# A change to a kernel

A Trainium2 kernel in Tile. Each change is traced through the code before it is run; then its result is given, and at the end why.

## The inputs

From the reference program:

~~~python
D_MODEL = 1024
BATCH = 1
SEQ = 256
DEPTH = 2
D_FF = 2816
DN_HEADS = 4
DN_HEAD_DIM = 128
DN_KEY_DIM = DN_HEADS * DN_HEAD_DIM
DN_VAL_DIM = DN_HEADS * DN_HEAD_DIM
DN_CONV = 4
DN_CHUNK = 64
CV_CHANNELS = 512
CV_KERNEL = 31
MLA_HEADS = 4
MLA_Q_LORA = 384
MLA_KV_LORA = 256
MLA_NOPE = 128
MLA_ROPE = 64
MLA_V = 128
ATTN_BLOCK = 128
ROPE_THETA = 10000.0
N_BRANCHES = 3
DEEPNORM_ALPHA = (2 * DEPTH) ** 0.25
DEEPNORM_BETA = (8 * DEPTH) ** -0.25
NORM_EPS = 1e-5
IN_SIZES = (DN_KEY_DIM, DN_KEY_DIM, DN_VAL_DIM, DN_VAL_DIM, DN_HEADS, DN_HEADS,
            2 * CV_CHANNELS, MLA_Q_LORA, MLA_KV_LORA, MLA_ROPE, N_BRANCHES * D_MODEL)
D_IN = sum(IN_SIZES)
DEPTH_2 = 1
D_MIX = D_MODEL
D_LRU = D_MIX // 2
D_ATTN = D_MIX - D_LRU
N_LRU_BLOCKS = 8
LRU_BLOCK = D_LRU // N_LRU_BLOCKS
CONV_WIDTH = 4
LRU_C = 8.0
N_HEADS = 8
HEAD_DIM = D_ATTN // N_HEADS
MOBA_BLOCK = 256
MOBA_TOPK = 3
Q_CHUNK = 32
REL_BUCKETS = 32
REL_MAX_DIST = 128
N_GROUPS = 4
EXPERTS_PER_GROUP = 8
def setup_inputs(seed=0):
    out = dict(first_inputs(seed))
    for name, value in second_inputs(seed + 1).items():
        if name != "x":
            out[name + "_2"] = value
    return out
def setup_inputs(seed=0):
    import zlib
    import numpy as np
    out = dict(_drawn_inputs(seed))
    spreads = {}
    factors = {'b_gate': 8.0,
     'dn_a_log': 3.704,
     'dn_norm_w': 27.286,
     'cv_glu_b': 8.0,
     'cv_dw_b': 8.0,
     'cv_ln_g': 8.0,
     'cv_ln_b': 8.0,
     'cv_b_pw2': 8.0,
     'mla_q_norm_w': 8.0,
     'mla_kv_norm_w': 8.0,
     'b_ada_2': 3.498,
     'conv_b_2': 6.182,
     'w_gate_a_2': 2.793,
     'b_gate_a_2': 55.992,
     'b_gate_x_2': 8.0,
     'norm_lru_g_2': 8.0,
     'norm_attn_g_2': 8.0,
     'ln1_b_2': 2.717,
     'b_router_group_2': 56.506,
     'b_router_expert_2': 54.953,
     'ln2_b_2': 2.76}
    for name, (base, spread) in spreads.items():
        noise = np.random.default_rng([zlib.crc32(name.encode()), seed]).standard_normal(out[name].shape)
        drawn = base * np.exp(spread * noise) if base else spread * noise
        out[name] = jnp.asarray(drawn.astype(out[name].dtype))
    for name, factor in factors.items():
        out[name] = (out[name] * factor).astype(out[name].dtype)
    return out
~~~

## The kernel

This version passes the check below. Parts that the changes do not touch are left out, as marked.

~~~python
import numpy as np
from contextlib import ExitStack
import concourse.bass as bass
import concourse.tile as tile
from concourse import mybir
F32 = mybir.dt.float32
F32R = mybir.dt.float32r
I32 = mybir.dt.int32
AF = mybir.ActivationFunctionType
OP = mybir.AluOpType
AX = mybir.AxisListType
PSUM = bass.MemoryType.PSUM
UNIT = 1024
# ... lines 14 to 29 left out
def rows(w, k):
# ... lines 31 to 38 left out
def a_units(lay, w, cols):
    nk = w.shape[0] // 128
    tiles = [[rows(w, k)[:, c:c + 128] for k in range(nk)] for c in cols]
    per = max(1, 8 // nk)
    for i in range(0, len(tiles), per):
        lay.add(sum(tiles[i:i + per], []))
def b_units(lay, w, c0, c1):
    nk, n = w.shape[0] // 128, c1 - c0
    per = UNIT // n
# ... lines 48 to 52 left out
    tiles = lambda c0, n: [c0 + 128 * i for i in range(n)]
# ... lines 54 to 94 left out
def conv_constants():
# ... lines 96 to 98 left out
    own = three(np.arange(128) + 30)
    before = np.zeros((128, 240))
# ... lines 101 to 128 left out
    lay.add([rows(router, k) for k in range(8)])
# ... lines 130 to 135 left out
    for _ in range(4):
# ... lines 137 to 156 left out
        self.tiles = tiles
# ... lines 158 to 161 left out
class K:
    def __init__(self, ctx, tc, ap):
        self.tc, self.nc, self.ap = tc, tc.nc, ap
        nc = self.nc
        P = lambda name, bufs, **k: ctx.enter_context(tc.tile_pool(name=name, bufs=bufs, **k))
        self.const = P("const", 1)
        self.raw_p = P("raw", 3)
        self.wh_p = P("wh", 6)
        self.wl_p = P("wl", 6)
# ... lines 171 to 173 left out
        self.bt = P("bt", 2)
# ... lines 175 to 183 left out
        self.ps = self.psums.enter_context(tc.tile_pool(name="ps", bufs=1, space=PSUM))
        self.next_unit = 0
# ... lines 186 to 194 left out
        nc.gpsimd.iota(self.down, pattern=[[-1, 32]], base=64, channel_multiplier=0,
                       allow_small_or_imprecise_dtypes=True)
        self.ones = self.const.tile([128, 1], F32, name="ones")
# ... lines 198 to 203 left out
    def mask(self, i):
# ... lines 205 to 209 left out
    def t1(self, name, dt=F32):
        return self.s1.tile([128, 256], dt, name=name, tag="s1")
    def sm(self, n, name):
        return self.tiny.tile([128, 16], F32, name=name, tag="tiny")[:, :n]
    def bank(self, tag):
        if tag == "acc":
            return self.sums.tile([128, 512], F32, name=tag)
        return self.ps.tile([128, 512], F32, name=tag, tag=tag, bufs=2)
    def unit(self, n=UNIT, where="w", times=None):
        nc, u = self.nc, self.next_unit
        self.next_unit += 1
        raw = self.raw_p.tile([128, UNIT], F32, name="raw")
# ... lines 222 to 231 left out
        if where == "w":
            wh = self.wh_p.tile([128, UNIT], F32R, name="wh")
            wl = self.wl_p.tile([128, UNIT], F32R, name="wl")
        elif where == "g":
            w = self.gt.tile([128, 2, UNIT], F32R, name="wg", tag="gate")
            wh, wl = w[:, 0], w[:, 1]
        else:
            wh, wl = (self.bt.tile([128, UNIT], F32R, name=n, tag=n) for n in ("bh", "bl"))
# ... lines 240 to 249 left out
    def mm3(self, out, a, b, start, stop, skip=False):
        nc = self.nc
        (ah, al), (bh, bl) = a, b
        nc.tensor.matmul(out, ah, bh, start=start, stop=False, skip_group_check=skip)
        nc.tensor.matmul(out, ah, bl, start=False, stop=False, skip_group_check=skip)
        return nc.tensor.matmul(out, al, bh, start=False, stop=stop, skip_group_check=skip)
# ... lines 256 to 258 left out
    def transposes(self, p, srcs):
        return [self.nc.tensor.transpose(p[:, 128 * j:128 * j + 128], s, self.ident) for j, s in enumerate(srcs)]
    def proj_a(self, xT, ncol, use, tag="gu", nk=8):
        for _ in self.gen_a(xT, ncol, use, tag, nk):
            pass
    def gen_a(self, xT, ncol, use, tag="gu", nk=8):
        xh, xl = xT
        per = max(1, 8 // nk)
        for c in range(0, ncol, 2):
            p = self.bank(tag).rearrange("p (j t) -> p j t", j=2)
            for j in range(2):
                if (c + j) % per == 0:
                    wh, wl = self.unit(min(per, ncol - c - j) * nk * 128)
# ... lines 272 to 277 left out
        for _ in self.gen_b(xT, n, use, tag, nk):
            pass
    def gen_b(self, xT, n, use, tag="gu", nk=8, where="w"):
        xh, xl = xT
        per = UNIT // n
        units = []
        for t in range(2):
            p = self.bank(tag)
            ts = slice(128 * t, 128 * t + 128)
            for k in range(nk):
                if t == 0 and k % per == 0:
                    units.append(self.unit(min(per, nk - k) * n, where[len(units) % len(where)]))
                wh, wl = units[k // per]
# ... lines 291 to 304 left out
        for _ in self.gen_out(xT, acc, nk, start, pat, times):
            pass
        return acc
    def gen_out(self, xT, acc, nk=8, start=False, pat="wwgwbwwg", times=None):
        xh, xl = xT
        units = [self.unit(where=pat[k], times=times) for k in range(nk)]
        for t in range(2):
# ... lines 312 to 314 left out
            for k in range(nk):
                wh, wl = units[k]
# ... lines 317 to 321 left out
    def ffn(self, xT, coef, part):
# ... lines 323 to 330 left out
        def gu(c, t, prev):
# ... lines 332 to 334 left out
            for d in range(8):
                if d == 4 and prev:
                    turn(*prev)
                wh, wl = units[c][d // 2]
# ... lines 339 to 354 left out
        def down(c, t):
# ... lines 356 to 358 left out
            for half in range(2):
                for k in range(2):
                    wh, wl = units[c][4 + k]
# ... lines 362 to 365 left out
        prev = None
        for u in seq + [(a, 0), (b, 0)]:
# ... lines 368 to 374 left out
            prev = u
        for _ in ada:
# ... lines 377 to 387 left out
        self.nc.sync.dma_start(t, bass.AP(tensor=src.tensor, offset=src.offset + row * n, ap=[[0, 128], [1, n]]))
        return t
    def rsqrt(self, out, in_, add, mul=1.0):
        nc, n = self.nc, in_.shape[-1]
        v = self.sm(n, "rsv")
        nc.vector.tensor_scalar(v, in_, mul, add, op0=OP.mult, op1=OP.add)
# ... lines 394 to 398 left out
        st = self.sm(12, "st").rearrange("p (a b) -> p a b", a=2)
# ... lines 400 to 429 left out
        for tr in self.turns:
# ... lines 431 to 439 left out
    def new_bT(self):
        return [self.bt.tile([128, 4, 256], F32R, name=n, tag=n) for n in ("bh", "bl")]
    def rope_tables(self):
# ... lines 443 to 445 left out
        nc.sync.dma_start(pos_i, bass.AP(tensor=src.tensor, offset=src.offset, ap=[[1, 128], [128, 2]]))
        pos = self.const.tile([128, 2], F32, name="pos")
# ... lines 448 to 450 left out
        nc.sync.dma_start(inv, bass.AP(tensor=src.tensor, offset=src.offset, ap=[[0, 128], [1, 32]]))
        self.cs = self.const.tile([128, 2, 2, 32], F32, name="cs")
# ... lines 453 to 479 left out
    def mixer1(self, l, xT, coef):
        nc = self.nc
        st = type("State", (), {})()
        st.l, st.xT = l, xT
        st.cols = self.const.tile([128, N_COLS], F32, name="cols", tag="cols", bufs=1)
        nc.sync.dma_start(st.cols, self.ap["mixcols"][l])
        st.row = self.bcast("mixrow", l, N_ROW, self.const, "row")
        st.half = self.const.tile([128, 28], F32, name="half", tag="half", bufs=1)
# ... lines 488 to 491 left out
        main, fill = self.delta(st), self.others(st)
        for _ in main:
            next(fill, None)
        for _ in fill:
# ... lines 496 to 508 left out
        self.proj_a(st.yT, 8, third, nk=4)
# ... lines 510 to 512 left out
        st.sml = []
        st.cq, st.ckv = self.new_bT(), self.new_bT()
# ... lines 515 to 550 left out
    def qkv(self, st):
        nc = self.nc
        st.ch = {}
        C = lambda i: st.cols[:, i:i + 1]
# ... lines 555 to 571 left out
    def delta(self, st):
# ... lines 573 to 619 left out
        st.scale_q = cq
        yield
        st.o = []
        S = None
        for t in range(2):
            ts = slice(128 * t, 128 * t + 128)
            c1 = lambda a, h: a[:, 4 * t + h:4 * t + h + 1]
            pg = self.bank("acc")
# ... lines 628 to 652 left out
            X, XT = self.ta("X"), self.ta("XT")
# ... lines 654 to 727 left out
        st.yT = self.new_bT()
# ... lines 729 to 745 left out
    def others(self, st):
        nc, xT, row = self.nc, st.xT, st.row
        C = lambda i: st.cols[:, i:i + 1]
# ... lines 749 to 819 left out
        st.gate = {}
        def gate(b):
            g = st.gate[b] = self.gt.tile([128, 8, 256], F32, name="gate", tag="gate")
# ... lines 823 to 828 left out
        for _ in conv():
# ... lines 830 to 834 left out
        def use_qr(t, p):
# ... lines 836 to 843 left out
            x1, x2 = r5[:, :, :32], r5[:, :, 32:]
# ... lines 845 to 856 left out
        yield from self.gen_b(st.cq, 256, use_qr, nk=3)
# ... lines 858 to 863 left out
        yield from self.gen_a(st.cq, 4, keep(qn), nk=3)
        yield from self.gen_a(st.ckv, 4, keep(kn), nk=2)
# ... lines 866 to 869 left out
        yield from self.gen_b(st.ckv, 512, use_v, nk=2)
# ... lines 871 to 881 left out
        yield from self.gen_a(oT, 8, first, nk=4)
# ... lines 883 to 888 left out
        yield from self.gen_a(ycT, 8, second, nk=4)
        st.z = []
# ... lines 891 to 898 left out
        yield from gate(0)
    def attention(self, st, qn, kn, vv, qrT, krT, oT, between):
        nc = self.nc
        sc = 192.0 ** -0.5
        neg = self.mask(M_NEG)
        for i in range(2):
# ... lines 905 to 907 left out
            qs = slice(128 * i, 128 * i + 128)
            m, nm, sums, rc = (self.sm(4, k) for k in ("mx", "nm", "sums", "rc"))
            banks = [self.bank("tr") for _ in range(nk)]
            P = [self.t2("P") for _ in range(nk)]
            sv, pv = [], []
            for h in range(4):
                s = banks[h * nk // 4][:, (h * w) % 512:(h * w) % 512 + w]
                sv.append(s)
                pv.append(P[h * nk // 4][:, (h * w) % 512:(h * w) % 512 + w])
# ... lines 917 to 919 left out
            for b, bk in enumerate(banks):
                v = bk.rearrange("p (h k) -> p h k", h=n)
                nc.vector.tensor_add(v[:, :, w - 128:], v[:, :, w - 128:], neg[:, None, :].to_broadcast([128, n, 128]))
                nc.vector.tensor_reduce(m[:, n * b:n * b + n], v, axis=AX.X, op=OP.max)
            nc.vector.tensor_scalar_mul(nm, m, -sc)
            for h in range(4):
                nc.scalar.activation(pv[h], sv[h], AF.Exp, scale=sc, bias=nm[:, h:h + 1], accum_out=sums[:, h:h + 1])
# ... lines 927 to 929 left out
            next(between, None)
            yield
            PT = []
            for kt in range(nk):
                pp = self.bank("tr")
                self.transposes(pp, [pv[h][:, 128 * kt:128 * kt + 128] for h in range(4)])
                t = self.t2("PT")
                nc.scalar.activation(t, pp, AF.Copy)
                PT.append(t)
            po = self.bank("tr")
            for h in range(4):
                hs = slice(128 * h, 128 * h + 128)
                for kt in range(nk):
                    nc.tensor.matmul(po[:, hs], vv[kt][:, hs], PT[kt][:, hs], start=kt == 0, stop=kt == nk - 1)
            self.split(oT[0][:, :, qs], oT[1][:, :, qs], po.rearrange("p (h q) -> p h q", h=4))
            next(between, None)
            yield
# ... lines 947 to 963 left out
    def ada(self, part):
# ... lines 965 to 967 left out
        if part == 3:
            cols = self.cols2 = self.const.tile([128, N_COLS2], F32, name="cols2", tag="cols", bufs=1)
# ... lines 970 to 976 left out
        c = [self.ta("c") for _ in range(2)]
        for k in range(2):
            nc.sync.dma_start(c[k], bass.AP(tensor=src.tensor, offset=src.offset + 512 * k, ap=[[0, 128], [1, 512]]))
            nc.scalar.activation(c[k], c[k], AF.Silu)
        for i in range(12):
            j = 12 * part + i
            for k in range(2):
                raw = self.ta("ada")
                nc.sync.dma_start(raw, self.ap["wada"][j][:, 512 * k:512 * k + 512])
                ins = nc.vector.scalar_tensor_tensor(raw, raw, 1.0, c[k], op0=OP.mult, op1=OP.mult,
                                                     accum_out=self.mod2[:, k, j:j + 1])
                self.after(ins, self.behind)
            if i % 4 != 2:
                yield
# ... lines 991 to 1000 left out
    def mod_rows(self, js, g=None):
        nc = self.nc
        if g is None:
            g = self.gt.tile([128, 8, 256], F32, name="mrow", tag="gate").rearrange("p a b -> p (a b)")
        out = []
        for n, j in enumerate(js):
            for half in range(2):
                p = self.bank("tr")
                for i in range(4):
                    col = self.mod[:, 8 * j + 4 * half + i:8 * j + 4 * half + i + 1]
                    nc.tensor.matmul(p[:, 128 * i:128 * i + 128], col.to_broadcast([128, 128]), self.ident,
                                     start=True, stop=True)
                nc.scalar.activation(g[:, 1024 * n + 512 * half:1024 * n + 512 * half + 512], p, AF.Copy)
            out.append(g[:, 1024 * n:1024 * n + 1024])
        return out
    def norm_mod(self, src, eps, gb, h, js, xT, rows=None, ready=None):
        nc = self.nc
        sc, sh = (self.mod[:, 8 * j:8 * j + 8] for j in js)
        if rows:
            rsc, rsh = self.mod_rows(js)
        kept = []
        def modulate(t, behind=None):
            for s, v in zip(half, kept[t]):
# ... lines 1024 to 1027 left out
        def lower(t, behind=None):
            for s, v in zip(half, kept[t]):
                ins = nc.gpsimd.tensor_tensor(out=rows[t][1][:, s], in0=v, in1=rows[t][0][:, s].bitcast(F32), op=OP.subtract)
                if behind:
                    self.after(ins, behind)
        def upper(t, behind=None):
            for s, v in zip(half, kept[t]):
                ins = nc.scalar.activation(rows[t][0][:, s], v, AF.Copy)
                if behind:
                    self.after(ins, behind)
        half = [slice(512 * k, 512 * k + 512) for k in range(2)]
        for t in range(2):
            if t and rows:
# ... lines 1041 to 1045 left out
            for s, xk, k in zip(half, x, range(2)):
                n = self.t2("n")
                nc.vector.scalar_tensor_tensor(n, xk, mu, gb[0][:, s], op0=OP.subtract, op1=OP.mult)
                nc.vector.scalar_tensor_tensor(h[t][:, s], n, rs, gb[1][:, s], op0=OP.mult, op1=OP.add,
                                               accum_out=s1[:, k:k + 1])
# ... lines 1051 to 1054 left out
            for s, k in zip(half, range(2)):
                nc.scalar.activation(jq, h[t][:, s], AF.Square, bias=w[:, 0:1], scale=1.0 / 32, accum_out=s2[:, k:k + 1])
# ... lines 1057 to 1059 left out
            ts = slice(128 * t, 128 * t + 128)
            vs = []
            whole = self.raw_p.tile([128, UNIT], F32, name="raw") if rows else None
            for s, k in zip(half, range(2)):
                v = whole[:, s] if rows else self.t2("v")
                nc.scalar.activation(v, h[t][:, s], AF.Identity, bias=w[:, 3:4], scale=w[:, 2:3])
                p = self.bank("tr")
# ... lines 1067 to 1079 left out
            if t and not rows:
                self.hold = [ends] * 2 + [None] * 2
            kept.append(vs)
            yield
        if not rows:
# ... lines 1085 to 1089 left out
    def mixer2(self, xT, h, ln):
        nc = self.nc
        cols = self.cols2
        C = lambda i: cols[:, i:i + 1]
# ... lines 1094 to 1096 left out
        def use_v(t, p):
            v = self.t2("vv")
            nc.scalar.activation(v, p, AF.Copy)
            vv.append(v)
        gv = self.gen_b(xT, 512, use_v, where="ppqq")
        next(gv)
        for g in (ln, gv):
            for _ in g:
                pass
        g1, = self.mod_rows((2,))
        bias = self.gt.tile([128, 8, 2, 128], F32, name="bias", tag="gate")
        nc.sync.dma_start(bias.rearrange("p a b c -> p (a b c)"), self.ap["relbias"])
        nc.vector.tensor_add(bias[:, :, 1], bias[:, :, 1], self.mask(M_NEG)[:, None, :].to_broadcast([128, 8, 128]))
        qT, kz = [], []
        def use_q(c, p):
            t = self.t2("qT")
            nc.scalar.activation(t, flat(p), AF.Copy)
            qT.extend([t[:, :256], t[:, 256:]])
        self.proj_a(xT, 4, use_q)
        def use_k(c, p):
            for j in range(2):
# ... lines 1118 to 1120 left out
                nc.scalar.activation(t[:64, :256], p[:64, j], AF.Copy)
                nc.scalar.activation(t[64:, 256:], p[64:, j], AF.Copy)
# ... lines 1123 to 1125 left out
        def use_x(c, p):
            o = self.t2("xc")
            for j in range(2):
                oj = o[:, 256 * j:256 * j + 256]
                w0 = D_CONV + 4 * (c + j)
                nc.vector.tensor_scalar(oj, p[:, j], C(w0 + 3), C(D_CB + c + j), op0=OP.mult, op1=OP.add)
                for s in (1, 2, 3):
                    nc.vector.scalar_tensor_tensor(oj[:, s:], p[:, j, :256 - s], C(w0 + 3 - s), oj[:, s:],
# ... lines 1134 to 1136 left out
        def gates():
            raw = self.raw_p.tile([128, UNIT], F32, name="raw")
            nc.sync.dma_start(raw, self.ap["wpk"][self.next_unit])
            self.next_unit += 1
            wg = [self.ta("wg") for _ in range(2)]
            for k in range(2):
                nc.scalar.activation(wg[k], raw[:, 512 * k:512 * k + 512], AF.Copy)
            for k, (lst, b0) in enumerate(((la, D_BA), (gi, D_BX))):
                for c in range(0, 4, 2):
                    p = self.bank("gu")
                    o = self.ta("rg")
                    for j in range(2):
                        js = slice(256 * j, 256 * j + 256)
                        nc.tensor.matmul(p[:, js], wg[k][:, 128 * (c + j):128 * (c + j) + 128], xc[c // 2][:, js],
                                         start=True, stop=True)
                        nc.scalar.activation(o[:, js], p[:, js], AF.Tanh, bias=hb[:, 4 * k + c + j:4 * k + c + j + 1], scale=0.5)
                        if k == 0:
                            nc.vector.tensor_scalar(o[:, js], o[:, js], 1.0, sp[:, c + j:c + j + 1], op0=OP.add, op1=OP.mult)
                    lst.append(o)
        hs = []
        def lru():
# ... lines 1158 to 1170 left out
            for i in range(2):
                nc.vector.tensor_mul(gi[i], gi[i], aa2[i])
                hl = self.ta("hl")
                for j in range(2):
                    js = slice(256 * j, 256 * j + 256)
# ... lines 1176 to 1180 left out
        def norms(sq, t, col):
            nc.tensor.matmul(pn[:, col:col + 1], sq, self.ones, start=True, stop=True)
            self.rsqrt(rs[:, col:col + 1], pn[:, col:col + 1], 1e-5, 1.0 / 512)
        def attention(i):
            nk = i + 1
            w = 128 * nk
            qs = slice(128 * i, 128 * i + 128)
            n = 4 // nk
            po = self.bank("acc").rearrange("p (c t) -> p c t", c=4)
            for hg in range(2):
                nm, sums, rc = self.sm(4, "nm"), self.sm(4, "sums"), self.sm(4, "rc")
                Ps, sv = [self.t2("P") for _ in range(nk)], []
                for b in range(nk):
                    bk = self.bank("tr")
# ... lines 1195 to 1201 left out
                    nc.vector.tensor_reduce(nm[:, n * b:n * b + n], v3(Ps[b]), axis=AX.X, op=OP.max, negate=True)
                for m in range(4):
                    Ph = Ps[m * nk // 4][:, (m * w) % 512:(m * w) % 512 + w]
                    nc.scalar.activation(Ph, Ph, AF.Exp, bias=nm[:, m:m + 1], accum_out=sums[:, m:m + 1])
# ... lines 1206 to 1209 left out
                yield
                PT = []
                for kt in range(nk):
                    pp = self.bank("tr")
                    self.transposes(pp, [sv[m][:, 128 * kt:128 * kt + 128] for m in range(4)])
                    t = self.t2("PT")
                    nc.scalar.activation(t, pp, AF.Copy)
                    PT.append(t)
                for m in range(4):
                    hh = 4 * hg + m
                    half = slice(64 * (m % 2), 64 * (m % 2) + 64)
                    for kt in range(nk):
                        nc.tensor.matmul(po[half, hh // 2], vv[kt][:, 64 * hh:64 * hh + 64],
                                         PT[kt][:, 128 * m:128 * m + 128], start=kt == 0, stop=kt == nk - 1)
            o = self.t2("oat")
            o4 = o.rearrange("p (c t) -> p c t", c=4)
            nc.scalar.activation(o, flat(po), AF.Copy)
# ... lines 1227 to 1233 left out
        def use_y(c, p):
# ... lines 1235 to 1238 left out
            self.gain(hs[i].rearrange("p (j t) -> p j t", j=2), c, D_NL, mT, slice(0, 256))
# ... lines 1240 to 1244 left out
        for g in (a0, x, a0, x, a0):
            next(g, None)
        gates()
        next(x, None)
        next(a1)
        lru()
        for g in (y, a1, y, a1, y):
            next(g, None)
# ... lines 1253 to 1258 left out
        def res(t, q):
            if q == 0:
                next(ga)
# ... lines 1262 to 1265 left out
                next(gl)
# ... lines 1267 to 1270 left out
    def gain(self, o, c, gcol, mT, ts):
        nc = self.nc
        for j in range(o.shape[1]):
            g = self.cols2[:, gcol + c + j:gcol + c + j + 1]
            nc.scalar.activation(mT[0][:, c + j, ts], o[:, j], AF.Copy, scale=g)
            nc.vector.scalar_tensor_tensor(mT[1][:, c + j, ts], o[:, j], g, mT[0][:, c + j, ts].bitcast(F32),
                                           op0=OP.mult, op1=OP.subtract)
    def cuts(self, tile):
        at = 0
        def cut(p, n):
            nonlocal at
# ... lines 1282 to 1284 left out
    def router(self, xT, late):
        nc, mo = self.nc, self.mo
# ... lines 1287 to 1298 left out
        raw = self.raw_p.tile([128, UNIT], F32, name="raw")
        nc.sync.dma_start(raw[:, :288], self.ap["wpk"][self.next_unit][:, :288])
        self.next_unit += 1
        wx = self.wh_p.tile([128, UNIT], F32R, name="wh")[:, :576].rearrange("p (k n) -> p k n", k=8)
        r3 = raw[:, :288].rearrange("p (k n) -> p k n", k=8)
        nc.scalar.activation(wx[:, :, :36], r3, AF.Copy)
        nc.vector.tensor_sub(wx[:, :, 36:], r3, wx[:, :, :36].bitcast(F32))
        p = self.bank("gu")[:72, :256]
# ... lines 1307 to 1309 left out
        lt = self.t1("lt")
        self.behind = nc.scalar.activation(lt[:72], p, AF.Identity, bias=rb[:72, :1])
        for _ in late:
            pass
        L = self.bank("tr")[:, :72].rearrange("p (t n) -> p t n", t=2)
# ... lines 1315 to 1318 left out
        def best(x, n):
            m, hot, place = new(1), new(n), new(1)
            nc.vector.tensor_reduce(m, x, axis=AX.X, op=OP.max)
            nc.vector.tensor_tensor(out=hot, in0=x, in1=wide(m, n), op=OP.is_equal)
            nc.vector.tensor_tensor(out=hot, in0=hot, in1=down[:, :, :n], op=OP.mult)
            nc.vector.tensor_reduce(place, hot, axis=AX.X, op=OP.max)
            nc.vector.tensor_tensor(out=hot, in0=hot, in1=wide(place, n), op=OP.is_equal)
            return m, hot
# ... lines 1327 to 1337 left out
        def weights():
            dg, gs, d, w1, w2, G, H = new(4), new(1), new(1), new(1), new(1), new(32), new(32)
            nc.vector.tensor_tensor(out=dg, in0=g4, in1=wide(mg, 4), op=OP.subtract)
            nc.scalar.activation(dg, dg, AF.Exp)
            nc.vector.tensor_reduce(gs, dg, axis=AX.X, op=OP.add)
            nc.vector.tensor_sub(d, m2, m1)
            nc.scalar.activation(d, d, AF.Exp)
            nc.vector.scalar_tensor_tensor(w1, d, 1.0, gs, op0=OP.add, op1=OP.mult)
            nc.vector.reciprocal(w1, w1)
            nc.vector.tensor_mul(w2, w1, d)
            nc.vector.tensor_tensor(out=G, in0=A, in1=wide(w1, 32), op=OP.mult)
            nc.vector.tensor_tensor(out=H, in0=B, in1=wide(w2, 32), op=OP.mult)
            nc.vector.tensor_add(G, G, H)
            gx = mo.tile([128, 2, 64], F32R, name="gx")
            self.split(gx[:, :, :32], gx[:, :, 32:], G)
            return gx
        return A, B, weights
    def moe(self, xT, rows, late, h):
        nc, tc = self.nc, self.tc
        self.stage.close()
        mo = self.mo = self.stage.enter_context(tc.tile_pool(name="mo", bufs=1))
        pool_ps = self.psums
        pool_ps.close()
        self.ps = pool_ps.enter_context(tc.tile_pool(name="ps1", bufs=1, space=PSUM))
        acc, g2 = self.opened
        own = self.gt.tile([128, 4, 512], F32, name="own", tag="gate")
        iota = own[:, 3]
        nc.gpsimd.iota(iota, pattern=[[1, 512]], base=0, channel_multiplier=0, allow_small_or_imprecise_dtypes=True)
        self.rw = own[:, 2]
        cut = self.cuts(own[:, 1])
        self.fold, ef, lo, one_f, S = cut(72, 36), cut(32, 32), cut(64, 4), cut(128, 32), cut(64, 32)
        cut = self.cuts(self.wl_p.tile([128, UNIT], F32R, name="wl"))
        before, ones, er, C, M, C2, act, before2, hot = (
            cut(p, n) for p, n in ((128, 128), (128, 128), (32, 32), (128, 66), (128, 128), (128, 128), (64, 4), (32, 64), (64, 128)))
        C, M, C2 = (a.rearrange("p (t e) -> p t e", t=2) for a in (C, M, C2))
        hot = hot.rearrange("p (c j) -> p c j", c=4)
        zeros = mo.tile([128, 128], F32R, name="zeros")
        nc.gpsimd.iota(ef, pattern=[[0, 32]], base=0, channel_multiplier=1, allow_small_or_imprecise_dtypes=True)
        nc.gpsimd.iota(lo, pattern=[[128, 4]], base=0, channel_multiplier=0, allow_small_or_imprecise_dtypes=True)
        nc.vector.tensor_sub(before, self.mask(M_UP), self.ident)
        nc.vector.tensor_scalar(ones, self.ident, 0.0, 1.0, op0=OP.mult, op1=OP.add)
        nc.vector.tensor_scalar_mul(zeros, self.ident, 0.0)
        nc.vector.memset(one_f, 1.0)
        nc.vector.tensor_copy(er, ef)
        nc.vector.tensor_scalar_mul(C[:, :, :1], self.ident[:, :2].unsqueeze(2), 0.0)
        A, B, weights = self.router(xT, late)
        dup = lambda a: a.unsqueeze(2).to_broadcast([128, 2, 2, 32])
        nc.vector.tensor_tensor(out=M.rearrange("p t (d e) -> p t d e", d=2)[:, :, 0], in0=A, in1=B, op=OP.add)
        nc.scalar.activation(M[:, :, 32:], M[:, :, :32].bitcast(F32), AF.Copy)
        for t in range(2):
            nc.vector.tensor_tensor_scan(C[:, t, 1:], one_f, M[:, t, :32].bitcast(F32), 0.0, op0=OP.mult, op1=OP.add)
        mm = nc.tensor.matmul
        pe = self.bank("gu")[:64, :4]
        for t in range(2):
            mm(pe[:, :2], M[:, t], ones[:, :2], start=t == 0, stop=t == 1)
# ... lines 1393 to 1405 stand in the diff
        nc.vector.tensor_scalar(t1, lo, 128.0, end, op0=OP.add, op1=OP.min)
        nc.vector.tensor_scalar_max(t2, lo, st)
        nc.vector.tensor_tensor(out=act, in0=t1, in1=t2, op=OP.is_gt)
        rank = self.bank("gu")
        nc.scalar.activation(before2.rearrange("p (a b) -> p a b", a=2), before[:32, None, :32].bitcast(F32).to_broadcast([32, 2, 32]), AF.Copy)
        mm(rank[:64, :4], before2, act[:32], start=True, stop=True)
        key = S[:, 16:20]
        nc.vector.scalar_tensor_tensor(key, act.bitcast(F32), 64.0, rank[:64, :4], op0=OP.mult, op1=OP.subtract)
        nc.vector.tensor_tensor(out=hot, in0=key.unsqueeze(2).to_broadcast([64, 4, 32]),
                                in1=self.down[:64, None, :].to_broadcast([64, 4, 32]), op=OP.is_equal)
        pl = self.bank("gu")[:32, :132]
        mm(pl[:, :128], er, hot[:32].rearrange("p c j -> p (c j)"), start=True, stop=True)
        mm(pl[:, 128:], ones[:32, :32], act[:32], start=True, stop=True)
        items = mo.tile([1, 8], I32, name="items")
        lists, count = pl[:1, :128].rearrange("p (c j) -> p c j", c=4), pl[:1, 128:]
        tmp = self.t1("list")
        R, n8 = tmp[:1, :136].rearrange("p (c j) -> p c j", c=4), tmp[:1, 136:144]
        six = self.t1("six")[:1, :128].rearrange("p (c j) -> p c j", c=4)
        nc.vector.tensor_scalar_mul(six, lists, 6.0)
        nc.vector.tensor_copy(items[:, 4:], six[:, :, 0])
        nc.vector.tensor_copy(items[:, :4], count)
        nc.vector.tensor_reduce(R[:, :, 33], six, axis=AX.X, op=OP.max)
        nc.vector.tensor_copy(n8[:, :4], count)
        nc.vector.tensor_copy(n8[:, 4:7], six[:, 1:, 0])
        nc.vector.tensor_scalar_add(n8[:, 7:], R[:, 3, 33:], 4.0)
        wide = lambda a: a.unsqueeze(2).to_broadcast([1, 4, 33])
        nc.vector.tensor_tensor(out=R[:, :, :33], in0=iota[:1, None, :33].to_broadcast([1, 4, 33]), in1=wide(n8[:, :4]),
                                op=OP.is_equal)
        nc.vector.tensor_tensor(out=R[:, :, :33], in0=R[:, :, :33], in1=wide(n8[:, 4:]), op=OP.mult)
        nc.vector.tensor_tensor(out=R[:, :, :32], in0=R[:, :, :32], in1=six, op=OP.add)
        table = mo.tile([1, 4, 34], I32, name="table")
        nc.vector.tensor_copy(table, R)
        pos = mo.tile([128, 2, 2], F32, name="pos")
        P = self.wl_p.tile([128, UNIT], F32R, name="wl").rearrange("p (t r) -> p t r", t=2)
# ... lines 1440 to 1507 stand in the diff
            return hh, hl
        def down(w, hT, y):
            for half in range(2):
                s = slice(512 * half, 512 * half + 512)
                for k in range(2):
                    ks = slice(128 * k, 128 * k + 128)
                    self.mm3(y[half], (hT[0][:, ks], hT[1][:, ks]), (w[k][0][:, s], w[k][1][:, s]), False, k == 1, True)
        def finish(c, y):
            yg = self.gt.tile([128, 2, 1024], F32, name="yg", tag="gate")[:, 0]
            for half in range(2):
                s = slice(512 * half, 512 * half + 512)
                nc.vector.tensor_mul(yg[:, s], y[half], g2[:, s])
            for t in range(2):
# ... lines 1521 to 1535 stand in the diff
                        with tc.issue_after(i.ins):
                            hT = turn()
                        if not j:
                            down(wd, hT, y)
# ... lines 1540 to 1547 stand in the diff
                finish(c - 1, y)
            sg = self.t1("sg")
            nc.scalar.activation(sg, g[:, :256], AF.Silu)
# ... lines 1551 to 1569 stand in the diff
                    nest.enter_context(tc.If(n > j))
                    prev, e = e, follow
                    follow = entry(flat, 34 * c + j + 1)
                    item(c, j, e, prev, follow, y)
        down(ahead, turn(), y)
        finish(3, y)
        return acc
    def opening(self, h):
        def ready(t):
            if t == 0:
                g2, = self.mod_rows((5,), self.const.tile([128, 1024], F32, name="g2", tag="cv", bufs=1))
                self.opened = self.acc_banks(), g2
            for t, half in (((0, 0), (0, 1), (1, 0)), ((1, 1),))[t]:
                ins = self.nc.tensor.matmul(self.opened[0][t][half], self.ident, h[t][:, 512 * half:512 * half + 512],
                                            start=True, stop=False, skip_group_check=True)
            return ins
        return ready
def body(ctx, tc, ap):
    k = K(ctx, tc, ap)
    nc = tc.nc
    xT = k.new_xT()
    for d in range(0, 8, 2):
        x2 = k.t2("x2").rearrange("p (a b) -> p a b", a=2)
        nc.scalar.dma_start(x2, ap["xT"][:, d:d + 2])
        k.split(xT[0][:, d:d + 2], xT[1][:, d:d + 2], x2)
    c1, e1 = 0.5 / ALPHA1, 1e-5 / (ALPHA1 * ALPHA1)
    for l in range(2):
        acc = k.ffn(xT, c1, 2 * l)
        xT = k.new_xT()
        k.layer_norm(acc, e1, "ln1", l, xT)
        acc = k.mixer1(l, xT, c1)
        xT = k.new_xT()
        k.layer_norm(acc, e1, "ln2", l, xT)
        acc = k.ffn(xT, c1, 2 * l + 1)
        if l == 0:
            xT = k.new_xT()
            k.layer_norm(acc, e1, "ln3", l, xT)
    hp = k.gt.tile([128, 2, 1024], F32, name="h", tag="gate")
    h = [hp[:, t] for t in range(2)]
    src = acc
# ... lines 1610 to 1612 left out
    next(ln)
    res = k.mixer2(xT, h, ln)
    xT = k.new_xT()
    rows = [[k.bt.tile([128, 1024], F32R, name=n, tag=n) for n in ("bh", "bl")] for _ in range(2)]
    late = k.norm_mod(res, e2, k.norm_rows("ln4", 0), h, (4, 3), xT, rows, k.opening(h))
    for _ in range(2):
        next(late)
    acc = k.moe(xT, rows, late, h)
    for t in range(2):
        k.norm_out(acc[t], e2, k.last_rows, t)
FIRST = ["w_in", "b_gate", "dn_conv_w", "dn_a_log", "dn_dt_bias", "dn_norm_w", "dn_w_o", "cv_glu_b", "cv_dw_w",
         "cv_dw_b", "cv_ln_g", "cv_ln_b", "cv_w_pw2", "cv_b_pw2", "mla_q_norm_w", "mla_w_uq", "mla_kv_norm_w",
         "mla_w_ukv", "mla_w_o", "w_out"]
def layout(I):
    lay = Layout()
    p2 = {n: I[n][0] for n in I if n.endswith("_2") and n not in ("c_2", "rel_bias_2")}
    per = [{n: I[n][l] for n in FIRST} for l in range(2)]
    for l in range(2):
        ffn_units(lay, I["ffn1_w_gate"][l], I["ffn1_w_up"][l], I["ffn1_w_down"][l])
        mixer_units(lay, per[l])
# ... lines 1633 to 1636 left out
    half = 32
    return {
        "wpk": lay.array(),
# ... lines 1640 to 1642 left out
        "inv_freq": (10000.0 ** (-np.arange(half) / half)).astype(np.float32),
# ... lines 1644 to 1647 left out
        "mixcols": np.stack([mixer_cols(p) for p in per]),
        "mixrow": np.stack([mixer_row(p) for p in per]),
# ... lines 1650 to 1657 left out
def kernel(**inputs):
# ... lines 1659 to 1661 left out
    arrays = layout({n: np.asarray(a) for n, a in inputs.items()})
    ap = {n: nc.dram_tensor(n, a.shape, mybir.dt.from_np(a.dtype), kind="ExternalInput").ap()
          for n, a in arrays.items()}
# ... lines 1665 to 1670 left out
~~~

## The check

Each version is built for the chip and then run in the instruction-level simulator with its race detector on. The run must end, and the outputs must be finite and agree with the reference within bounds. A version can fail by a data race, a semaphore race, a deadlock, NaN or inf, wrong values, a read of memory that it has not written, or a refusal by the build. The simulator fills memory that was never written with NaN and refuses most reads of bytes that still belong to an earlier tile. Tile gives a tile its slot at its first write; tiles of one tag take their slots in the order in which the code first writes them, while other ready work may be reordered; a deadlock over slots is found when the kernel is built.

## Change 1, to the kernel above

~~~diff
--- before.py
+++ after.py
@@ -1393,13 +1393,50 @@
         nc.scalar.activation(C2.rearrange("p t (d e) -> p t d e", d=2), C[:, :, None, :32].bitcast(F32).to_broadcast([128, 2, 2, 32]), AF.Copy)
         for t in range(2):
             mm(pe[:, 2:], C2[:, t], ones[:, :2], start=t == 0, stop=t == 1)
-        base = self.bank("tr")[:, :64].rearrange("p (t e) -> p t e", t=2)
+        base = self.bank("tr")[:, :96]
+        base = base, base[:, :64].rearrange("p (t e) -> p t e", t=2)
         for t in range(2):
-            mm(base[:, t], before, M[:, t, :32], start=True, stop=False)
+            mm(base[1][:, t], before, M[:, t, :32], start=True, stop=False)
             if t:
-                mm(base[:, t], ones, M[:, 0, :32], start=False, stop=False)
+                mm(base[1][:, t], ones, M[:, 0, :32], start=False, stop=False)
             for u in range(2):
-                mm(base[:, t], ones, C[:, u, :32], start=False, stop=u == 1)
+                mm(base[1][:, t], ones, C[:, u, :32], start=False, stop=u == 1)
+        upto = base[0][:1, 64:]
+        for t in range(2):
+            mm(upto, ones[:, :1], C[:, t, 1:], start=t == 0, stop=t == 1)
+        none = mo.tile([1, 34], F32, name="none")
+        nc.vector.scalar_tensor_tensor(none[:, :32], upto, 0.0, one_f[:1], op0=OP.is_equal, op1=OP.mult,
+                                       accum_out=none[:, 32:33])
+        opens = mo.tile([1, 1], I32, name="opens")
+        nc.vector.tensor_scalar_mul(opens, none[:, 32:33], 6.0)
+        u0 = self.next_unit
+        raws = 0
+        h = self.t1("h")
+        def load(e, q, edge=False):
+            nonlocal raws
+            if edge:
+                raw = mo.tile([128, UNIT], F32, name="raw", tag="edge", bufs=2)
+            else:
+                raws += 1
+                raw = self.raw_p.tile([128, UNIT], F32, name="raw") if raws % 5 < 3 else \
+                    mo.tile([128, UNIT], F32, name="raw", tag="raw", bufs=2)
+            nc.sync.dma_start(raw, self.ap["wpk"][bass.ds(e + (u0 + q), 1)].rearrange("a p f -> p (a f)"))
+            if q < 2:
+                wh, wl = ahead[q]
+            elif q < 4:
+                wh, wl = new_w()
+            else:
+                wh, wl = (self.bt.tile([128, UNIT], F32R, name=n, tag=n) for n in ("bh", "bl"))
+            nc.scalar.activation(wh, raw, AF.Copy)
+            nc.vector.tensor_sub(wl, raw, wh.bitcast(F32))
+            return wh, wl
+        new_w = lambda: (self.wh_p.tile([128, UNIT], F32R, name="wh"), self.wl_p.tile([128, UNIT], F32R, name="wl"))
+        ahead = [new_w() for _ in range(2)]
+        def entry(tile, i):
+            return nc.sync.value_load(tile[:1, i:i + 1], min_val=0, max_val=190)
+        e = entry(opens, 0)
+        for q in (0, 1):
+            load(e, q)
         st, end, t1, t2, act2 = S[:, 0:1], S[:, 1:2], S[:, 4:8], S[:, 8:12], S[:, 12:16]
         nc.vector.tensor_copy(st, pe[:, 2:3])
         nc.vector.tensor_add(end, st, pe[:, :1])
@@ -1440,68 +1477,59 @@
         jk = self.t1("jk")
         for t in range(2):
             for i, X in enumerate((A, B)):
-                nc.vector.scalar_tensor_tensor(jk[:, :32], base[:, t], 1.0, X[:, t], op0=OP.mult, op1=OP.mult,
+                nc.vector.scalar_tensor_tensor(jk[:, :32], base[1][:, t], 1.0, X[:, t], op0=OP.mult, op1=OP.mult,
                                                accum_out=pos[:, t, i:i + 1])
-            nc.vector.tensor_scalar(P[:, t], iota, pos[:, t, 0:1], None, op0=OP.is_equal)
-            nc.vector.scalar_tensor_tensor(P[:, t], iota, pos[:, t, 1:2], P[:, t].bitcast(F32), op0=OP.is_equal, op1=OP.add)
-        xs = [mo.tile([128, 8, 512], F32R, name="xs%d" % i) for i in range(2)]
-        for d in range(8):
-            ds = slice(128 * d, 128 * d + 128)
-            for i in range(2):
-                p = self.bank("gu" if i else "tr")
-                for t in range(2):
-                    mm(p, rows[t][i][:, ds], P[:, t], start=t == 0, stop=t == 1)
-                if i == 0:
-                    nc.scalar.activation(xs[i][:, d], p, AF.Copy)
-                else:
-                    nc.vector.tensor_copy(xs[i][:, d], p)
-        gx = weights()
-        own = own[:64]
-        pg = self.bank("gu")[:64]
-        for t in range(2):
-            mm(pg, gx[:, t], P[:, t], start=t == 0, stop=t == 1)
-        nc.vector.tensor_scalar(own[:, 0], iota[:64], st, None, op0=OP.is_ge)
-        nc.vector.scalar_tensor_tensor(own[:, 0], iota[:64], end, own[:, 0], op0=OP.is_lt, op1=OP.mult)
-        mine = self.wh_p.tile([128, UNIT], F32R, name="wh")[:64]
-        nc.vector.tensor_mul(mine[:, :512], own[:, 0], pg)
-        pi = self.bank("tr")[:, :128]
-        for c in range(4):
-            mm(pi[:, 32 * c:32 * c + 32], mine[:, 128 * c:128 * c + 128], hot[:, c], start=True, stop=True)
+        def places(s):
+            for t in range(2):
+                nc.vector.tensor_scalar(P[:, t, s], iota[:, s], pos[:, t, 0:1], None, op0=OP.is_equal)
+                nc.vector.scalar_tensor_tensor(P[:, t, s], iota[:, s], pos[:, t, 1:2], P[:, t, s].bitcast(F32),
+                                               op0=OP.is_equal, op1=OP.add)
+        def gather(xs, s, per, bank):
+            n = s.stop - s.start
+            for k in range(0, 8, per):
+                for i in range(2):
+                    p = bank()[:, :per * n].rearrange("p (d r) -> p d r", d=per)
+                    for d in range(per):
+                        for t in range(2):
+                            mm(p[:, d], rows[t][i][:, 128 * (k + d):128 * (k + d) + 128], P[:, t, s], start=t == 0, stop=t == 1)
+                    if i == 0:
+                        nc.scalar.activation(xs[i][:, k:k + per], p, AF.Copy)
+                    else:
+                        nc.vector.tensor_copy(xs[i][:, k:k + per], p)
+                    yield
+        x0, x1 = ([mo.tile([128, 8, n], F32R, name="xs%d" % i) for i in range(2)] for n in (128, 384))
+        chunks = [x0] + [[x[:, :, 128 * c:128 * c + 128] for x in x1] for c in range(3)]
+        places(slice(0, 128))
+        tags = iter(("tr", "gu", "tr", "gu"))
+        for _ in gather(x0, slice(0, 128), 4, lambda: self.bank(next(tags))):
+            pass
+        places(slice(128, 512))
         gate = mo.tile([128, 128], F32, name="gate")
-        nc.vector.tensor_copy(gate, pi)
         PT = mo.tile([128, 4, 256], F32, name="PT")
-        for c in range(0, 4, 2):
-            p = self.bank("tr")
-            self.transposes(p, [P[:, t, 128 * (c + i):128 * (c + i) + 128].bitcast(F32) for i in range(2) for t in range(2)])
-            nc.scalar.activation(PT[:, c:c + 2], p.rearrange("p (c t) -> p c t", c=2), AF.Copy)
-        pool_ps.close()
+        def gates():
+            gx = weights()
+            mask = own[:64, 0]
+            nc.vector.tensor_scalar(mask, iota[:64], st, None, op0=OP.is_ge)
+            nc.vector.scalar_tensor_tensor(mask, iota[:64], end, mask, op0=OP.is_lt, op1=OP.mult)
+            pg = self.bank("tr")[:64]
+            for t in range(2):
+                mm(pg, gx[:, t], P[:, t], start=t == 0, stop=t == 1)
+            mine = self.wh_p.tile([128, UNIT], F32R, name="wh")[:64]
+            nc.vector.tensor_mul(mine[:, :512], mask, pg)
+            yield
+            pi = self.bank("tr")[:, :128]
+            for c in range(4):
+                mm(pi[:, 32 * c:32 * c + 32], mine[:, 128 * c:128 * c + 128], hot[:, c], start=True, stop=True)
+            nc.vector.tensor_copy(gate, pi)
+            yield
+            for c in range(0, 4, 2):
+                p = self.bank("tr")
+                self.transposes(p, [P[:, t, 128 * (c + i):128 * (c + i) + 128].bitcast(F32) for i in range(2) for t in range(2)])
+                nc.scalar.activation(PT[:, c:c + 2], p.rearrange("p (c t) -> p c t", c=2), AF.Copy)
+                yield
         self.last_rows = self.norm_rows("ln5", 0)
-        ps = self.ps = pool_ps.enter_context(tc.tile_pool(name="ps2", bufs=1, space=PSUM))
-        u0 = self.next_unit
-        raws = 0
-        h = self.t1("h")
-        def load(e, q, edge=False):
-            nonlocal raws
-            if edge:
-                raw = mo.tile([128, UNIT], F32, name="raw", tag="edge", bufs=2)
-            else:
-                raws += 1
-                raw = self.raw_p.tile([128, UNIT], F32, name="raw") if raws % 5 < 3 else \
-                    mo.tile([128, UNIT], F32, name="raw", tag="raw", bufs=2)
-            nc.sync.dma_start(raw, self.ap["wpk"][bass.ds(e + (u0 + q), 1)].rearrange("a p f -> p (a f)"))
-            if q < 2:
-                wh, wl = ahead[q]
-            elif q < 4:
-                wh, wl = new_w()
-            else:
-                wh, wl = (self.bt.tile([128, UNIT], F32R, name=n, tag=n) for n in ("bh", "bl"))
-            nc.scalar.activation(wh, raw, AF.Copy)
-            nc.vector.tensor_sub(wl, raw, wh.bitcast(F32))
-            return wh, wl
-        new_w = lambda: (self.wh_p.tile([128, UNIT], F32R, name="wh"), self.wl_p.tile([128, UNIT], F32R, name="wl"))
-        ahead = [new_w() for _ in range(2)]
         def turn():
-            p = ps.tile([128, 512], F32, name="tr", tag="tr")
+            p = self.ps.tile([128, 512], F32, name="tr", tag="tr")
             self.transposes(p, [h[:, :128], h[:, 128:]])
             hh, hl = self.t1("hh", F32R), self.t1("hl", F32R)
             self.split(hh, hl, p[:, :256])
@@ -1521,15 +1549,13 @@
                 for half in range(2):
                     mm(acc[t][half], PT[:, c, 128 * t:128 * t + 128], yg[:, 512 * half:512 * half + 512],
                        start=False, stop=c == 3, skip_group_check=True)
-        def entry(tile, i):
-            return nc.sync.value_load(tile[:1, i:i + 1], min_val=0, max_val=190)
-        def item(c, j, e, prev, follow, y):
+        def item(c, j, e, prev, follow, y, fill=()):
             if prev is not None and not j:
                 wd = [load(prev, q, True) for q in (4, 5)]
             w = ahead + [load(e, q) for q in (2, 3)]
             if j:
                 wd = [load(prev, q) for q in (4, 5)]
-            g = ps.tile([128, 512], F32, name="gu", tag="gu")
+            g = self.bank("gu") if fill else self.ps.tile([128, 512], F32, name="gu", tag="gu")
             for d in range(8):
                 if d == 4:
                     if prev is not None:
@@ -1540,8 +1566,9 @@
                     for q in (0, 1):
                         load(follow, q)
                 s = slice(512 * (d % 2), 512 * (d % 2) + 512)
-                cs = slice(128 * c, 128 * c + 128)
-                i = self.mm3(g, (xs[0][:, d, cs], xs[1][:, d, cs]), (w[d // 2][0][:, s], w[d // 2][1][:, s]), d == 0, d == 7)
+                i = self.mm3(g, (chunks[c][0][:, d], chunks[c][1][:, d]), (w[d // 2][0][:, s], w[d // 2][1][:, s]), d == 0, d == 7)
+                for f in fill:
+                    next(f, None)
             if j:
                 down(wd, hT, y)
             elif c:
@@ -1551,19 +1578,26 @@
             nc.vector.scalar_tensor_tensor(h, sg, gate[:, 32 * c + j:32 * c + j + 1], g[:, 256:], op0=OP.mult, op1=OP.mult)
         y = None
         flat = table.rearrange("p c j -> p (c j)")
-        e = entry(items, 4)
-        for q in (0, 1):
-            load(e, q)
         for c in range(4):
             prev = None
             if c:
                 prev = entry(flat, 34 * c - 1)
                 e = entry(items, 4 + c)
             follow = entry(flat, 34 * c + 1)
-            item(c, 0, e, prev, follow, y)
+            if c:
+                item(c, 0, e, prev, follow, y)
+            else:
+                rest = gather(x1, slice(128, 512), 1, lambda: self.bank("tr"))
+                fill = [gates(), rest, rest]
+                item(c, 0, e, prev, follow, y, fill)
+                for f in fill:
+                    for _ in f:
+                        pass
+                pool_ps.close()
+                ps = self.ps = pool_ps.enter_context(tc.tile_pool(name="ps2", bufs=1, space=PSUM))
             y = [ps.tile([128, 512], F32, name="y", tag="y", bufs=2) for _ in range(2)]
             for half in range(2):
-                mm(y[half], zeros, xs[0][:, 0], start=True, stop=True)
+                mm(y[half], zeros, x0[0][:, :4].rearrange("p a b -> p (a b)"), start=True, stop=True)
             n = nc.values_load(items[:1, c:c + 1], min_val=1, max_val=32)
             with ExitStack() as nest:
                 for j in range(1, 32):
~~~

### Trace

1. Hunks in order.
   - Hunk 1: `base` becomes a pair over a 96-column "tr" bank. It adds `upto` (columns 64..95, partition 0) and the `mo` tiles `none` and `opens`. It moves `u0`, `h`, `load`, `new_w`, `ahead` and `entry` up, and issues the first two weight loads.
   - Hunk 2: `P` is built in column slices by `places`. `xs` [128,8,512] is replaced by `x0` (128 columns) and `x1` (384 columns). `gather` and `gates` become generators, and the norm row load comes before the gates.
   - Hunk 3: `entry` is removed from its old place, `item` gets `fill`, and `g` comes from `self.bank("gu")` when filling.
   - Hunk 4: the operands become `chunks[c]`, and the fills are stepped once per `d`.
   - Hunk 5: the early `e` load is removed. The first item runs with fills, after which the PSUM pools are swapped. The zero matmul reads `x0[0][:, :4]`.

2. Does `upto` damage `base`? The `base` groups write columns 0..63 and stop, and `upto` then starts in the same bank. The PSUM page of the Trainium skill says a starting matmul clears bits, not data. No later matmul adds to `base`, so its sums stand. Output [1,32] from `ones[:, :1]` and `C[:, t, 1:]` (columns 1..32 of 33) agrees in shape.

3. Is `opens` the same value as `items[4]`? `C[p,t,1+e]` is the running count through expert e, and `upto[e]` sums it over all 256 tokens. `is_equal` 0 marks each expert before the first one in use, and the accumulator counts them. If experts 0 and 1 are empty, the count is 2 and `opens` is 12. `six[:, 0, 0]` was 6 times the first expert of chunk 0, so the value agrees. `one_f` is written by the `memset` and `C` by the scan, both before the read. The instruction has one PSUM input and one SBUF input on the vector engine, which is legal. `none[:, 32:33]` is written before `opens` reads it, and column 33 is never read.

4. Does moving `u0` change it? `self.router` has already advanced `next_unit`. Between the old place and the new one, no printed line calls `self.unit`, and the body of `norm_rows` is left out. On the printed lines the value holds. Moving `h = self.t1("h")` does not move its slot, since its first write is still the last line of `item`.

5. Do the weight pools fit during the first item? For "wl": the cut tile, two of `ahead`, `P`, and the two for q = 2, 3 make six, and `wl_p` has 6. For "wh": `ahead` 2, `mine` 1, q = 2, 3 give 5 of 6. `prev` is None, so no "bh"/"bl" tile is wanted while `rows` holds both slots of each. That closes.

6. The PSUM banks. The first gather calls its bank function for k = 0, 4 and i = 0, 1, which is four times, and the iterator holds four tags. Each use fills 4 * 128 = 512 columns, one bank. The second gather uses 1 * 384 columns and makes 16 steps, two per `d` over eight trips, so it drains about when the item does. `gates` makes four steps. `g` keeps one "gu" slot while the fills use "tr". Nothing blocks here.

7. The new gather buffers. The line is `x0, x1 = ([mo.tile([128, 8, n], F32R, name="xs%d" % i) for i in range(2)] for n in (128, 384))`. For n = 128 the names are "xs0" and "xs1". For n = 384 they are "xs0" and "xs1" again. No `tag` and no `bufs` are given, and `mo` is opened with `bufs=1`. Do the two pairs get separate slots?

8. What tag does a named tile have? The passing code makes `xs` in one list, two tiles live together in a pool of one buffer, distinguished only by `name="xs%d" % i`. A tag from the variable would have put both in one slot. In the other direction, `raw_p`, `wh_p` and `wl_p` are called from several places under different variables (`mine`, `wx`, `P`, an argument of `cuts`) with the same name, sharing the pool's buffers. Moreover `load` gives explicit tags "edge" and "raw" to two tiles both named "raw" in `mo`. So the name is the tag where none is given. `x0[0]` and `x1[0]` therefore share tag "xs0" with one slot of 8 * 384 * 4 = 12288 bytes, and `x0[1]` and `x1[1]` share "xs1".

9. When is the slot of "xs0" first taken, and when is it free? `x0[0]` is first written by the activation in the first `gather`, so it takes the slot. `x1[0]` is first written by the activation in `rest`, stepped inside `item(0, 0, ...)`, and needs `x0[0]` released. Release follows every access of `x0[0]`:
   - the `self.mm3` reads of `chunks[0][0][:, d]` for d up to 7 in that item;
   - the reads of all further items j = 1..31 of chunk 0 under `tc.If`;
   - `mm(y[half], zeros, x0[0][:, :4]...)` for c = 0, 1, 2 and 3.

10. Could reordering let those accesses go first? Take the last, c = 3. Its `y` tiles come from tag "y" with `bufs=2`, so they need the `y` of c = 2 read by `finish(2, y)`. That follows `down` on `h`, which chunk 2's items compute from `chunks[2]`, slices of `x1`. So: write of `x1[0]` waits for release of `x0[0]`, which waits for the c = 3 zero matmul, which waits for items that read `x1[0]`, which wait for its write. The cycle holds in any order and on any data. Tag "xs1" likely has a similar bind: its slot is wanted by `rest` in the first item, while chunk 0's later items, which read `x0[1]` in their `tc.If` blocks, take their PSUM tiles from pool `ps2`, opened on the banks of the closed `ps1` that `rest` uses.

11. Remaining places. `places(slice(128, 512))` completes `P` before `gates` or `rest` reads it. `mask` is `own[:64, 0]`, the same bytes as before. `x0[0][:, :4]` flattens to 512 contiguous columns, the width of `y`. `pool_ps.close()` follows the draining of all fills. `ps` in `moe` is bound before the `y` line uses it. None of these adds a fault.

12. Weighing. The values, shapes and PSUM order of the new opening path hold. The one fault is the pair of names reused in a one-buffer pool while both generations must be live together. It is a slot cycle, certain on every schedule and found at build, ahead of any simulated value. The remaining doubt is whether a default tag could be something other than the name, against which the `xs` list of the passing code speaks. The forecast is a deadlock over slots.

Verdict before the run: it deadlocks (chance of passing: 7 in 100).

### Result

The version deadlocked.

~~~text
DeadlockException: Deadlock detected!
Tile xs0_14881 (needed by I-14986, InstActivation from kernel.py::1496) is waiting for a slot of tag 'xs0' (without tag= or offset=, a tile's tag is its name) of pool 'mo' (bufs=1); all of that tag's slots are held by xs0_14879.
Tile tr_14994 (needed by I-14995, InstMatmult from kernel.py::1522) is waiting for a slot of tag 'tr' (without tag= or offset=, a tile's tag is its name) of pool 'ps1' (bufs=2); all of that tag's slots are held by tr_14983, tr_14987.
Tile xs1_14882 (needed by I-14990, InstTensorCopy from kernel.py::1498) is waiting for a slot of tag 'xs1' (without tag= or offset=, a tile's tag is its name) of pool 'mo' (bufs=1); all of that tag's slots are held by xs1_14880.
If the tiles on a line above must be live at the same time, raise bufs= for their tag or give some of them another tag.
  line 1700, in kernel: with tile.TileContext(nc) as tc:
~~~

## Trying a fix

Steps 7 to 10 found this: xs0_14881 and xs1_14882 (x1) wait for the single 'mo' slots held by xs0_14879 and xs1_14880 (x0). Matmul I-14995's tr_14994 waits behind blocked gather banks, a consequence. Both pairs need their own tags; putting the width in the name supplies them.

~~~diff
--- before.py
+++ after.py
@@ -1498,5 +1498,5 @@
                         nc.vector.tensor_copy(xs[i][:, k:k + per], p)
                     yield
-        x0, x1 = ([mo.tile([128, 8, n], F32R, name="xs%d" % i) for i in range(2)] for n in (128, 384))
+        x0, x1 = ([mo.tile([128, 8, n], F32R, name="xs%d_%d" % (n, i)) for i in range(2)] for n in (128, 384))
         chunks = [x0] + [[x[:, :, 128 * c:128 * c + 128] for x in x1] for c in range(3)]
         places(slice(0, 128))
~~~

Four names give four one-slot tags, so no write of x1 waits for x0, and the two "tr" banks drain. The four tiles take 2 * 4096 + 2 * 12288 = 32768 bytes per partition, exactly the total of the old xs pair. Only none and opens are extra, which could tip a full budget. A fault in the early opening load or in the left-out norm_rows could also have been hidden, but the printed path holds, so passing is likely. Chance of passing: 83 in 100.

The patched version passed the check.

The pass confirms that four separate tags end the slot deadlock, with the forecast 32768 bytes fitting beside `none` and `opens`; the patched version was not run on a chip. The patch cures the fault and keeps the whole change, giving up only the sharing of slots between the pairs. The pass shows that the early weight loads and the left-out body of `norm_rows`, on which the try rested, raise no fault in this whole version under the check, without printing that body.

## Why change 1 failed

The deciding rule is printed in the message: without `tag=` or `offset=`, a tile's tag is its name. A slot of a `bufs=1` pool then serves one live tile of that name at a time. Before the change a single `xs` pair, with two different names, served all four chunks, so no second generation ever asked for its slots.

On a chip. The build stops while the instructions are being ordered, so no program exists and nothing reaches a chip.

The trace in hindsight. The forecast was right, by the right cause: steps 7 to 10 hold, and the message settles the inference of step 8 about the tag.

Step 6 says "Nothing blocks here". That holds for the supply of banks taken by itself, but not for the failing build: the message shows both buffers of tag `tr` held and a matmul waiting for one. That shortage follows from the `xs` wait and is no separate fault, since the patched version leaves `tr` alone and passes.

Step 4 rested on the left-out body of `norm_rows`, and said so. The patched version keeps `u0` at its new place, which settles that doubt for the check.

To carry over. When a change splits one tile into two generations that must live together in a `bufs=1` pool, check that their tags differ (the tag is the name where neither `tag=` nor `offset=` is given) or that `bufs=` for the shared tag is raised to hold both. To see whether they must live together, follow the first write of the second against the last read of the first.
